# A change to a kernel

A Trainium2 kernel in Tile. Each change is traced through the code before it is run; then its result is given, and at the end why.

## The inputs

From the reference program:

~~~python
D_MODEL = 1024
BATCH = 1
SEQ = 1024
DEPTH = 1
D_PLE = 256
CONV_WIDTH = 4
NORM_EPS = 1e-6
RG_WIDTH = D_MODEL // 2
RG_BLOCKS = 8
RG_BLOCK = RG_WIDTH // RG_BLOCKS
RG_C = 8.0
GDN_HEADS = 8
GDN_DK = 128
GDN_DV = 128
GDN_KEY = GDN_HEADS * GDN_DK
GDN_VAL = GDN_HEADS * GDN_DV
GDN_CHUNK = 64
S5_WIDTH = D_MODEL // 2
S5_GROUP = 16
S5_GROUPS = S5_WIDTH // S5_GROUP
S5_STATE = 64
D_MIX = RG_WIDTH + GDN_VAL + S5_WIDTH
N_IN = 2 * RG_WIDTH + 2 * GDN_KEY + 2 * GDN_VAL + 2 * GDN_HEADS + 2 * S5_WIDTH
kernel_name = 'hymba_style_rglru_gdn_s5_hybrid'
_first_inputs = setup_inputs
_narrow_inputs = setup_inputs
~~~

The reference program's inputs, by name, type and shape:

~~~text
x: float32 [1, 1024, 1024]
p: float32 [1, 1, 1024, 256]
norm_g: float32 [1, 1024]
w_in: float32 [1, 1024, 6160]
rg_conv_w: float32 [1, 4, 512]
rg_conv_b: float32 [1, 512]
rg_w_a: float32 [1, 8, 64, 64]
rg_b_a: float32 [1, 512]
rg_w_x: float32 [1, 8, 64, 64]
rg_b_x: float32 [1, 512]
rg_lambda: float32 [1, 512]
gdn_conv_w: float32 [1, 4, 3072]
gdn_a_log: float32 [1, 8]
gdn_dt_bias: float32 [1, 8]
gdn_norm_g: float32 [1, 128]
s5_a_re: float32 [1, 32, 64]
s5_a_im: float32 [1, 32, 64]
s5_b_re: float32 [1, 32, 64, 16]
s5_b_im: float32 [1, 32, 64, 16]
s5_c_re: float32 [1, 32, 16, 64]
s5_c_im: float32 [1, 32, 16, 64]
s5_d: float32 [1, 512]
s5_log_dt: float32 [1, 32]
s5_w_glu: float32 [1, 512, 512]
s5_b_glu: float32 [1, 512]
w_out: float32 [1, 2048, 1024]
ple_norm_g: float32 [1, 1024]
ple_w_gate: float32 [1, 1024, 1024]
ple_w_proj: float32 [1, 256, 1024]
final_norm_g: float32 [1024]
~~~

## The kernel

This version passes the check below. Parts that the changes do not touch are left out, as marked.

~~~python
import math
from bisect import insort
from contextlib import ExitStack
from inspect import isgenerator
import numpy as np
import concourse.bacc as bacc
import concourse.bass as bass
import concourse.tile as tile
from concourse import bass_utils, mybir
F32 = mybir.dt.float32
F32R = mybir.dt.float32r
AF = mybir.ActivationFunctionType
ALU = mybir.AluOpType
PSUM = bass.MemoryType.PSUM
# ... lines 15 to 18 left out
P = 128
S = 1024
D = 1024
KB = D // P
NT = S // P
# ... lines 24 to 26 left out
SHARED = (3, 7)
SOLVE_G = 8
# ... lines 29 to 33 left out
        self.gen, self.lane, self.room, self.ready, self.prio, self.after, self.done = gen, lane, room, ready, prio, after, False
        self.name = gen.__name__
class Trunk:
# ... lines 37 to 40 left out
    PRIO = dict(squares=2, colsum=2, scale=2, split=2, drain=-1, save=-0.5, conv=1, gates=2, blocks=2, part_g=1, s5_out=1, shift=-1, k_post=1, q_post=1, v_post=-0.5, chain=1, chain_out=-1, finish=1, solve=1, levels=1, glu_prep=0.5, pre=1, glu_post=2, split_late=1, split_soon=-0.5, add=-0.5, ple_norm=2, s5_base=0.5, s5_tables=2, decay=2, decay_late=-1, wstream=-1, mstream=0.5)
    def __init__(self, tc, ins, out):
# ... lines 43 to 49 left out
        self.hleft, self.hdone, self.drains, self.cybusy, self.rawbusy = [KB, KB], set(), [], [], []
# ... lines 51 to 98 left out
    def account(self):
        code = self.nc.cur_bb.bb.instructions
        last = 0.0
        for ins in code[self.seen:]:
# ... lines 103 to 112 left out
            for w, t, r in acc:
                m = self.mem.get(t.name)
                if m is None:
                    m = self.mem[t.name] = {}
                    if hasattr(t, "tag"):
# ... lines 118 to 121 left out
                        old.append(t.name)
# ... lines 123 to 169 left out
    def fill(self, **kw):
# ... lines 171 to 174 left out
    def ps(self, pool, shape, reads=1):
        t = pool.tile(shape, F32, name=self.names[pool])
        self.open[t.name] = [pool, reads]
        return t
    def room(self, pool, n=1):
        return sum(p is pool for p, _ in self.open.values()) + n <= self.bufs[pool]
    def spawn(self, gen, lane, after=(), room=None, prio=None):
        t = Task(gen, lane, room, self.account(), self.PRIO.get(gen.__name__, 0) if prio is None else prio, tuple(after))
        self.tasks.append(t)
        self.tasks.sort(key=lambda z: z.prio)
        return t
    def step(self, t):
# ... lines 187 to 190 left out
        t.after = ()
        try:
            y = next(t.gen)
            if isinstance(y, tuple):
                t.lane, t.room = y
            else:
                t.lane, t.room = y or t.lane, None
        except StopIteration:
            t.done = True
# ... lines 200 to 202 left out
    def when(self, t):
        if not all(a.done for a in t.after):
            return None
        if t.room is not None and not (t.room() if callable(t.room) else self.room(t.room)):
            return None
        ready = max([t.ready] + [a.ready for a in t.after])
        e = {"v": DVE, "a": ACT, "g": POOL}.get(t.lane)
        return ready if e is None else max(ready, self.free.get(e, 0.0) - self.AHEAD[math.ceil(t.prio) + 1])
    def tick(self):
        self.account()
        side, go = 1, True
        while go:
            go = False
            for t in list(self.tasks):
                if t.lane == "pe" and not side:
                    continue
                w = self.when(t)
                if w is not None and w <= self.now:
                    side -= t.lane == "pe"
# ... lines 222 to 224 left out
    def wait(self, cond):
        while not cond():
            self.tick()
            if not cond():
                self.free[PE] = max(self.now, min(z for z in map(self.when, self.tasks) if z is not None))
    def need(self, *tasks):
        self.wait(lambda: all(t.done for t in tasks))
    def slot(self, tag, shape, name, dtype=F32):
        return self.wk.tile(shape, dtype, name=name, tag=tag, bufs=SLOTS[tag])
    def consts(self, pool):
# ... lines 235 to 237 left out
        nc.gpsimd.affine_select(out=c, in_=c, compare_op=ALU.not_equal, fill=1.0, base=0,
# ... lines 239 to 244 left out
        nc.gpsimd.affine_select(out=c, in_=self.ones, compare_op=ALU.is_ge, fill=0.0, base=0,
                                pattern=[[1, P]], channel_multiplier=-1)
        self.upper = c
    def load(self, pool, name, shape, src=None):
        t = pool.tile(shape, F32, name="c_" + name)
        self.nc.sync.dma_start(out=t, in_=self.i[name] if src is None else src)
# ... lines 251 to 273 left out
    def rstd_of(self, pool, ss, scale, eps, n, tag, bufs=2):
        x = pool.tile([P, n], F32, name=tag, bufs=bufs)
        self.nc.vector.tensor_scalar(out=x, in0=ss, scalar1=scale, scalar2=eps, op0=ALU.mult, op1=ALU.add)
        yield "v"
        return (yield from self.rsqrt(pool, x, n, tag, bufs))
# ... lines 279 to 282 left out
    def transpose_split(self, src, hi, lo, pool):
        nc = self.nc
        for q in range(2):
# ... lines 286 to 290 left out
            nc.scalar.copy(out=hi[:, ts], in_=pt)
            yield "v"
            nc.vector.tensor_tensor(out=lo[:, ts], in0=pt, in1=hi[:, ts].bitcast(F32), op=ALU.subtract)
    def norm_x(self, hpool, sp, startup, key):
# ... lines 295 to 298 left out
        H = [slice(0, 512), slice(512, 1024)]
        xt = [self.slot(tag, [P, S], "xt") for tag in ("dec", "dec", "AT", "AT", "raw", "raw", "qT", "qT")]
        there = {}
        for half in range(2):
# ... lines 303 to 314 left out
        def squares(half, box, sums):
            box.append(self.ps(self.psg, [P, 4, KB]))
            for k in range(KB):
# ... lines 318 to 320 left out
                sums.append(self.spawn(colsum(z, box[0], k), "pe", sums[-1:]))
# ... lines 322 to 325 left out
        def scale(half, box, sums):
            yield "v", lambda: len(sums) == KB and all(t.done for t in sums)
# ... lines 328 to 336 left out
            yield "pe", self.psg
            rb = self.ps(self.psg, [P, 512], KB)
            for t in range(4):
                self.mm(out=rb[:, t * P:(t + 1) * P], lhsT=r[:, t:t + 1].to_broadcast([P, P]), rhs=self.ident, start=True, stop=True)
            for k in range(KB):
                self.spawn(split(half, k, rb), "v")
        def split(half, k, rb):
            x, hi, lo = (z[:, H[half]] for z in (xt[k], self.hhi[:, k], self.hlo[:, k]))
# ... lines 345 to 351 stand in the diff
            self.hleft[half] -= 1
        for half in range(2):
            box, sums = [], []
            self.spawn(squares(half, box, sums), "a", room=lambda half=half: there[half, 0] <= self.now and self.room(self.psg))
            self.spawn(scale(half, box, sums), "v", room=lambda sums=sums: len(sums) == KB)
    def weight(self, key):
        nc = self.nc
        src, kb = (self.i["s5_w_glu"][key[1]], 4) if isinstance(key, tuple) else (self.i["w_blk"][key], KB)
        raw = self.wp.tile([P, kb, P], F32, name="wraw", bufs=1)
        nc.sync.dma_start(out=raw, in_=src)
        yield "a"
# ... lines 363 to 370 stand in the diff
    def take(self, key):
        self.need(self.wtask[key])
        if key in self.follow:
            self.fetch(self.follow[key])
        return self.wts.pop(key)
    def drain(self, ps, evac, half):
        r = evac(ps, half, slice(512 * half, 512 * half + 512))
        if isgenerator(r):
            yield from r
    def psum(self):
        self.need(*self.drains[-2:-1])
        return self.psp.tile([P, 512], F32, name="pp")
    def project(self, blk, evac, room=None, then=None):
        whi, wlo = self.take(blk)
        for half in range(2):
            sl = slice(512 * half, 512 * half + 512)
            ps = self.psum()
            n = 0
            for k in range(KB):
                self.wait(lambda: (half, k) in self.hdone)
                for w, h in ((whi, self.hhi), (whi, self.hlo), (wlo, self.hhi)):
                    self.fill(out=ps, lhsT=w[:, k, :], rhs=h[:, k, sl], start=(n == 0), stop=(n == 3 * KB - 1))
                    n += 1
            self.drains.append(self.spawn(self.drain(ps, evac, half), "a", self.drains[-1:], room))
            if then:
                then(half)
    def project_conv(self, blk, wconv, bias, act=None, after=()):
        nc = self.nc
        self.wait(lambda: all(z() for z in self.rawbusy[-2:-1]))
        raw = self.slot("raw", [P, 3 + S], "raw")
        self.rawbusy.append(lambda: all(t.done for t in out))
        y = self.slot("cy", [P, S], "cy")
# ... lines 403 to 408 stand in the diff
                yield
            if act:
                yield "a", lambda: all(t.done for t in after)
                yield from act(y, raw, sl)
        def evac(ps, half, sl):
# ... lines 414 to 426 stand in the diff
        nc = self.nc
        v = nc.vector
        raw = pool.tile([P, KB, 16], F32, name="baraw")
        nc.sync.dma_start(out=raw, in_=self.i["w_ba"])
# ... lines 431 to 436 left out
        nc.scalar.copy(out=wa[:, :, 0:16], in_=raw)
        nc.scalar.copy(out=wb[:, :, 0:16], in_=raw)
        nc.scalar.mul(out=wb[:, :, 16:32], in_=self.ones.rearrange("p (k c) -> p k c", k=KB), mul=0.0)
        yield "v"
        v.tensor_tensor(out=wa[:, :, 16:32], in0=raw, in1=wa[:, :, 0:16].bitcast(F32), op=ALU.subtract)
        bT = self.slot("kT", [32, S], "baT")
        for half in range(2):
            sl = slice(512 * half, 512 * half + 512)
            yield "pe", lambda: not self.hleft[half] and self.room(self.psa)
            ps = self.ps(self.psa, [32, 512])
# ... lines 447 to 454 left out
        ps = self.ps(self.psc, [P, NT, 32])
# ... lines 456 to 462 left out
        NZ = 68
        z = pool.tile([P, NZ], F32, name="spz")
        zh = z[:, :64].rearrange("p (h t) -> p h t", h=8)
        v.tensor_tensor(out=zh, in0=ba[:, :, 8:16].rearrange("p t h -> p h t"),
                        in1=dtb.unsqueeze(2).to_broadcast([P, 8, NT]), op=ALU.add)
        v.tensor_scalar(out=z[:, 64:68], in0=lam, scalar1=-1.0, scalar2=None, op0=ALU.mult)
        na = pool.tile([P, NZ], F32, name="spna")
        v.scalar_tensor_tensor(out=na, in0=z, scalar=-1.0, in1=z, op0=ALU.mult, op1=ALU.min)
        yield "a"
        e = pool.tile([P, NZ], F32, name="spe")
        nc.scalar.activation(out=e, in_=na, func=AF.Exp)
        ea = pool.tile([P, 8], F32, name="ea")
        nc.scalar.activation(out=ea, in_=alog, func=AF.Exp)
# ... lines 476 to 482 stand in the diff
        v.tensor_tensor(out=s, in0=e, in1=d, op=ALU.mult)
        s2 = pool.tile([P, NZ], F32, name="sps2")
        v.tensor_tensor(out=s2, in0=s, in1=s, op=ALU.mult)
        q = pool.tile([P, NZ], F32, name="spq")
# ... lines 487 to 493 left out
        sp = pool.tile([P, NZ], F32, name="sp")
        v.scalar_tensor_tensor(out=sp, in0=q, scalar=2.0, in1=z, op0=ALU.mult, op1=ALU.add)
        g = pool.tile([P, 8, NT], F32, name="gg")
        v.scalar_tensor_tensor(out=g, in0=sp[:, :64].rearrange("p (h t) -> p h t", h=8), scalar=-1.0,
                               in1=ea.unsqueeze(2).to_broadcast([P, 8, NT]), op0=ALU.mult, op1=ALU.mult)
        self.rsc = keep.tile([P, 4], F32, name="rsc")
        self.rsc2 = keep.tile([P, 4], F32, name="rsc2")
        v.tensor_scalar(out=self.rsc, in0=sp[:, 64:68], scalar1=4.0, scalar2=None, op0=ALU.mult)
        v.tensor_scalar(out=self.rsc2, in0=sp[:, 64:68], scalar1=-8.0, scalar2=None, op0=ALU.mult)
        self.beta = keep.tile([P, 64], F32, name="beta")
        v.tensor_scalar(out=self.beta.rearrange("p (h t) -> p h t", h=8), in0=th.rearrange("p t h -> p h t"),
                        scalar1=0.5, scalar2=0.5, op0=ALU.mult, op1=ALU.add)
        gf = g.rearrange("p h t -> p (h t)")
        yield "pe", self.psc
        ps = self.ps(self.psc, [P, 2, 64], 3)
# ... lines 509 to 515 stand in the diff
        yield "a"
        self.egl = keep.tile([P, 64], F32, name="egl")
        nc.scalar.activation(out=self.egl, in_=ps[:, 1, :], func=AF.Exp)
        self.ekd = keep.tile([P, 64], F32, name="ekd")
        nc.scalar.activation(out=self.ekd, in_=df, func=AF.Exp)
        self.egc = keep.tile([P, 64], F32, name="egc")
        nc.scalar.activation(out=self.egc, in_=gc, func=AF.Exp)
        yield "pe", self.psc
        pt = self.ps(self.psc, [64, P])
        self.tr(out=pt, in_=gc, identity=self.ident)
        yield "v"
        self.negc = keep.tile([P, 64], F32, name="negc")
        v.tensor_scalar(out=self.negc, in0=self.egc, scalar1=-1.0, scalar2=None, op0=ALU.mult)
        gr = pool.tile([64, P], F32, name="gr")
        v.tensor_copy(out=gr, in_=pt)
# ... lines 531 to 555 stand in the diff
            self.rw = self.slot("XT", [P, 2, 4, P], "rw")
            nc.gpsimd.memset(self.rw, 0.0)
            yield "d"
            for n, nm in enumerate(("rg_w_a", "rg_w_x")):
                for b in range(2):
# ... lines 561 to 563 left out
    def rg_tile(self, i, after):
        xr, raw, cv = self.project_conv(i, self.rcw[:, i, :], self.rcb[:, i:i + 1])
        box = []
        t = self.spawn(self.rg_post(i, xr, box), "pe", after=cv + after, room=self.psa)
        self.cybusy = [t]
        return t, box
    def rg_gate(self, i, box):
        sg = self.slot("sz", [P, S], "rsg")
        self.project(4 + i, lambda ps, half, sl: self.nc.scalar.activation(out=sg[:, sl], in_=ps, func=AF.Silu))
        box.extend((self.drains[-1], sg))
    def rg_post(self, i, xr, box):
# ... lines 575 to 577 left out
        H = [slice(0, 512), slice(512, 1024)]
        for w in range(2):
            ps = []
            for half in range(2):
                yield "pe", self.psa
                ps.append(self.ps(self.psa, [P, 512]))
                self.mm(out=ps[half], lhsT=self.rw[:, w, i, :], rhs=xr[:, H[half]], start=True, stop=True)
            for half in range(2):
                yield "a"
                nc.scalar.activation(out=(r, gi)[w][:, H[half]], in_=ps[half], func=AF.Sigmoid,
                                     bias=(self.rba, self.rbx)[w][:, i:i + 1])
        yield "a"
        T = self.slot("sz", [P, S], "rT")
        nc.scalar.activation(out=T, in_=r, func=AF.Tanh, scale=self.rsc[:, i:i + 1])
        yield "v"
        nc.vector.tensor_tensor(out=gi, in0=gi, in1=xr, op=ALU.mult)
        yield "a"
        nc.scalar.activation(out=r, in_=r, func=AF.Exp, scale=self.rsc2[:, i:i + 1])
# ... lines 596 to 607 stand in the diff
        nc.vector.tensor_tensor(out=T, in0=T, in1=gi, op=ALU.mult)
        yield
        nc.vector.tensor_tensor_scan(out=r, data0=om, data1=T, initial=0.0, op0=ALU.mult, op1=ALU.add)
        yield "v", lambda: box and box[0].done
        sg = box[1]
# ... lines 613 to 615 left out
    def exp_acc(self, T, x):
        nc = self.nc
        v = nc.vector
        xx = T("x")
        v.tensor_scalar(out=xx, in0=x, scalar1=-87.0, scalar2=None, op0=ALU.max)
        k = T("k")
# ... lines 622 to 625 left out
        th = T("t")
        yield "a"
        nc.scalar.activation(out=th, in_=xx, func=AF.Tanh, scale=0.5)
# ... lines 629 to 631 left out
        q = T("q")
        v.scalar_tensor_tensor(out=q, in0=th, scalar=2.0, in1=xx, op0=ALU.mult, op1=ALU.mult)
        e2 = T("e").bitcast(mybir.dt.int32)
        v.tensor_scalar(out=e2, in0=k, scalar1=127.0, scalar2=8388608.0, op0=ALU.add, op1=ALU.mult)
        e2 = e2.bitcast(F32)
        ex = T("ex")
        v.scalar_tensor_tensor(out=ex, in0=q, scalar=1.0, in1=e2, op0=ALU.add, op1=ALU.mult)
        return ex, q, e2
    def cmul(self, eng, outr, outi, ar, ai, br, bi, t1, t2):
# ... lines 641 to 644 left out
        tt(out=outr, in0=outr, in1=t1, op=ALU.subtract)
        tt(out=outi, in0=ar, in1=bi, op=m)
        tt(out=outi, in0=outi, in1=t2, op=ALU.add)
    def s5_base(self, keep, pool):
# ... lines 649 to 657 left out
        T = lambda n: small[:, next(free), :]
        wide = pool.tile([P, 32, 28], F32, name="s_w", bufs=1)
        yield "v"
        dt, _, _ = yield from self.exp_acc(T, ldt)
        yield
        ar, b = T("s_ar"), T("s_b")
        v.tensor_tensor(out=ar, in0=are, in1=dt, op=m)
        v.tensor_tensor(out=b, in0=aim, in1=dt, op=m)
        er, q, e2 = yield from self.exp_acc(T, ar)
        yield
        em = T("s_em")
        v.tensor_tensor(out=em, in0=q, in1=e2, op=m)
        v.scalar_tensor_tensor(out=em, in0=e2, scalar=-1.0, in1=em, op0=ALU.add, op1=ALU.add)
        k = T("s_k")
# ... lines 672 to 677 left out
        sn, shf = T("s_sn"), T("s_sh")
        yield "a", lambda: not self.hleft[GATE]
        nc.scalar.activation(out=sn, in_=b, func=AF.Sin)
        nc.scalar.activation(out=shf, in_=b, func=AF.Sin, scale=0.5)
        yield "v"
        v.tensor_tensor(out=shf, in0=shf, in1=shf, op=m)
        cs = T("s_cs")
        v.tensor_scalar(out=cs, in0=shf, scalar1=-2.0, scalar2=1.0, op0=m, op1=ALU.add)
        yield
        re, im, t1, t2 = T("s_re"), T("s_im"), T("s_t1"), T("s_t2")
# ... lines 688 to 690 left out
        den = T("s_den")
# ... lines 692 to 699 left out
        kr = keep.tile(sh, F32, name="s_kr")
        ki = keep.tile(sh, F32, name="s_ki")
# ... lines 702 to 704 left out
        v.tensor_tensor(out=t1, in0=t1, in1=t2, op=ALU.subtract)
# ... lines 706 to 714 left out
        for n in (1, 2, 4):
            bc = lambda a: a[:, :, n:n + 1].to_broadcast([P, 32, n])
# ... lines 717 to 719 left out
        K = lambda n, w: keep.tile(sh + [w], F32, name=n)
        Aq, Bq, Ag, Bg = K("s_Aq", 8), K("s_Bq", 8), K("s_Ag", 9), K("s_Bg", 9)
# ... lines 722 to 732 left out
        cpy(Ag[H0], pr[H0])
        ng(Ag[H1], pi[H1])
        ng(Bg[H0], pi[H0])
        ng(Bg[H1], pr[H1])
        self.s5p = (Aq, Bq, Ag, Bg)
        c8, s8 = keep.tile(sh, F32, name="s_c8"), keep.tile(sh, F32, name="s_s8")
        R8 = keep.tile(sh, F32, name="s_R8")
# ... lines 740 to 742 left out
        for _ in range(3):
# ... lines 744 to 746 left out
            v.tensor_tensor(out=c8, in0=c8, in1=t1, op=ALU.subtract)
# ... lines 748 to 751 left out
    def s5_tables(self, i, pool, tabs):
# ... lines 753 to 760 left out
        bre, bim, cre, cim, br, bi, G0 = (w[:, z] for z in range(7))
# ... lines 762 to 764 left out
        G = self.slot("kT", [P, 8, 8, 16], "s_G")
        kr, ki = (a[:, gs].unsqueeze(2).to_broadcast(sh) for a in self.s5k)
        Aq, Bq, Ag, Bg = (a[:, gs, :] for a in self.s5p)
        def outer(o, tt, a, x, b, y, n, eng):
            s4 = [P, 8, n, 16]
            xa = lambda z: z.unsqueeze(2).to_broadcast(s4)
            aa = lambda z: z.unsqueeze(3).to_broadcast(s4)
            eng.tensor_tensor(out=o, in0=xa(x), in1=aa(a), op=m)
            yield
            eng.tensor_tensor(out=tt, in0=xa(y), in1=aa(b), op=m)
            yield
            eng.tensor_tensor(out=o, in0=o, in1=tt, op=ALU.add)
# ... lines 777 to 789 stand in the diff
        Qf = Q.rearrange("p g j c -> p g (j c)")
        Gf = G.rearrange("p g l o -> p g (l o)")
        for q in range(2):
            pool_ = (self.psc, self.pso)[q]
# ... lines 794 to 807 left out
        while n < P:
            bc = lambda a: a[:, :, n - 1:n].to_broadcast([P, 8, n])
# ... lines 810 to 813 left out
        for q in range(2):
            pool_ = (self.psc, self.pso)[q]
            yield "pe", lambda: part.done and part.ready <= self.now and self.room(pool_)
            pt = self.ps(pool_, [16, 4, P])
            for k in range(4):
                gg = 4 * q + k
                self.mm(out=pt[:, k, 0:16], lhsT=Qf[:, gg, 112:128], rhs=G0[:, gg, :], start=True, stop=True)
# ... lines 821 to 827 left out
    def s5_in(self, i, tables, tabs, box, outs):
        sh = [P, 8, P]
        uP = self.slot("vn", sh, "s_uP")
        self.project(40 + i, lambda ps, half, sl: self.nc.scalar.copy(
            out=uP[:, :, 64 * half:64 * half + 64], in_=ps.rearrange("p (c j) -> p j c", j=8)))
        t = self.spawn(self.s5_post(i, uP, tabs), "d", tables + self.drains[-1:])
        outs.append(self.spawn(self.s5_out(i, uP, box), "d", outs[-1:] + [t], lambda: len(box) > 0))
        return t
    def s5_gate(self, i):
        nc = self.nc
        self.wait(lambda: all(z() for z in self.rawbusy[-2:-1]))
        sg = self.slot("raw", [P, 8, P], "s_sg")
        self.project(44 + i, lambda ps, half, sl: nc.scalar.activation(
# ... lines 841 to 844 left out
        sv = self.spawn(save_sg(), "d", self.drains[-1:])
        self.rawbusy.append(lambda: sv.done)
    def s5_post(self, i, uP, tabs):
# ... lines 848 to 859 left out
        def shift():
# ... lines 861 to 864 left out
                if j == 3:
                    yield
            self.shifted.add(i)
        shifted = self.spawn(shift(), "g")
        V = self.slot("on", sh, "s_V")
# ... lines 870 to 877 stand in the diff
            yield "a"
            nc.scalar.copy(out=V[:, G4[q], :], in_=pt)
            yield "v"
            v.tensor_tensor(out=t1[:, G4[q], :], in0=pt, in1=C[:, G4[q], :], op=m)
# ... lines 882 to 890 left out
        for gg in range(8):
            v.tensor_tensor_scan(out=Z[:, gg, :], data0=R8[:, gg:gg + 1].to_broadcast([P, P]), data1=t1[:, gg, :],
# ... lines 893 to 901 left out
        v.tensor_tensor(out=X[:, :, 1:], in0=Z[:, :, :P - 1], in1=C[:, :, :P - 1], op=m)
        yield
        v.tensor_tensor(out=Zs, in0=Zs, in1=Sn, op=m)
        yield
# ... lines 906 to 913 stand in the diff
                self.mm(out=pt[:, k, :], lhsT=Gf[:, gg, :], rhs=X[:, gg, :], start=False, stop=True)
            yield "a"
            nc.scalar.copy(out=Y[:, G4[q], :], in_=pt)
        yield "d"
# ... lines 918 to 931 left out
    def gdn_setup(self, cp):
        self.gcw = self.load(cp, "gdn_conv_w", [P, 24, 4])
        self.gng = self.load(cp, "gdn_norm_g", [P, 1])
# ... lines 935 to 945 left out
    def k_proj(self, h):
        nc, d = self.nc, self.hd[h]
        kT = d["kT"] = self.slot("kT", [P, S], "kT")
        def act(y, raw, sl):
            nc.scalar.activation(out=kT[:, sl], in_=y[:, sl], func=AF.Silu)
            yield
        y, raw, cv = self.project_conv(16 + h, self.gcw[:, 8 + h, :], None, act, self.posts[:3] if h < 2 else self.posts)
        d["k"] = self.spawn(self.k_post(h, cv), "d", after=cv[:1] + [self.decays[h]] + ([self.hd[h - 3]["levels"]] if h >= 3 else []))
    def sums(self, src, cv):
        nc = self.nc
        ss = self.tiny.tile([P, NT], F32, name="ss", bufs=2)
        for q in range(2):
            yield "pe", lambda: cv[q].done and cv[q].ready <= self.now and self.room(self.psg)
            pt = self.ps(self.psg, [P, 4, P], 4)
# ... lines 960 to 969 left out
    def k_post(self, h, cv):
# ... lines 971 to 973 left out
        dec = yield from self.load_dec(h)
        ss = self.tiny.tile([P, NT], F32, name="kss", bufs=2)
        AT = d["AT"] = self.slot("AT", [P, NT, P], "AT")
        yield "pe", lambda: cv[1].done and cv[1].ready <= self.now and self.room(self.psg, 2)
        pts = [self.ps(self.psg, [P, 4, P], 8) for _ in range(2)]
        for q, pt in enumerate(pts):
# ... lines 980 to 990 left out
        r = yield from self.rsqrt(self.tiny, ss, NT, "kr")
# ... lines 992 to 996 left out
        for q, pt in enumerate(pts):
# ... lines 998 to 1009 left out
    def solve(self, h0):
# ... lines 1011 to 1016 left out
        nc.gpsimd.affine_select(out=W, in_=W, compare_op=ALU.not_equal, fill=1.0, base=0,
                                pattern=[[1, 32], [-1, 32]], channel_multiplier=0)
        tmp = self.gp.tile([64, 256], F32, name="sT", bufs=1)
        e, lane = (nc.gpsimd, "g") if h0 >= SOLVE_G else (nc.vector, "v")
        yield lane
        for j in range(31):
            n, m = j + 1, 31 - j
            tv = tmp[:, :n * m].rearrange("p (c i) -> p c i", c=n)
            e.tensor_tensor(out=tv, in0=W[:, :n, j:j + 1].to_broadcast([64, n, m]),
                                    in1=A[:, j:j + 1, j + 1:].to_broadcast([64, n, m]), op=ALU.mult)
            yield
            e.tensor_tensor(out=W[:, :n, j + 1:], in0=W[:, :n, j + 1:], in1=tv, op=ALU.subtract)
# ... lines 1029 to 1031 left out
    def q_proj(self, h):
        nc, d = self.nc, self.hd[h]
        qT = d["qT"] = self.slot("qT", [P, S], "qT")
        def act(y, raw, sl):
            nc.scalar.activation(out=qT[:, sl], in_=y[:, sl], func=AF.Silu)
            yield
        y, raw, cv = self.project_conv(8 + h, self.gcw[:, h, :], None, act)
        d["q"] = self.spawn(self.q_post(h, cv), "d", after=cv[:1] + [d["k"]])
    def q_post(self, h, cv):
        nc, d = self.nc, self.hd[h]
        dec = yield from self.load_dec(h)
        ps = yield from self.sums(d["qT"], cv)
# ... lines 1044 to 1046 left out
        for q in range(2):
            yield "pe", self.psg
            pt = self.ps(self.psg, [P, 4, P])
# ... lines 1050 to 1053 left out
    def v_proj(self, h):
        nc, d = self.nc, self.hd[h]
        def act(y, raw, sl):
            nc.scalar.activation(out=y[:, sl], in_=y[:, sl], func=AF.Silu)
            yield
        y, raw, cv = self.project_conv(24 + h, self.gcw[:, 16 + h, :], None, act)
        d["v"] = self.spawn(self.v_post(h, y), "pe", after=cv + [d["k"]], room=self.psg)
        self.cybusy = [d["v"]]
    def v_post(self, h, y):
        nc, d = self.nc, self.hd[h]
        vn = d["vn"] = self.slot("vn", [P, NT, P], "vn")
        for q in range(2):
            pt = self.ps(self.psg, [P, 4, P])
# ... lines 1067 to 1069 left out
            nc.vector.tensor_tensor(out=vn[:, ts, :], in0=pt, in1=d["sk"][:, ts].unsqueeze(2).to_broadcast([P, 4, P]),
                                    op=ALU.mult)
            if q == 0:
                yield "pe", self.psg
    def z_proj(self, h):
        nc, d = self.nc, self.hd[h]
        sz = d["sz"] = self.slot("sz", [P, S], "sz")
        self.project(32 + h, lambda ps, half, sl: nc.scalar.activation(out=sz[:, sl], in_=ps, func=AF.Silu))
        d["z"] = self.drains[-1]
    def levels(self, h):
# ... lines 1080 to 1095 left out
        yield "pe", self.psa
        ps = self.ps(self.psa, [P, NT, 32], 2)
# ... lines 1098 to 1105 left out
        yield "pe", self.psa
        ps = self.ps(self.psa, [P, NT, 32], 3)
# ... lines 1108 to 1116 left out
        yield "pe", self.psa
        ps = self.ps(self.psa, [P, NT, 64])
# ... lines 1119 to 1123 left out
        yield "pe", self.psa
        ps = self.ps(self.psa, [P, NT, 64])
# ... lines 1126 to 1129 left out
    def chain(self, h):
# ... lines 1131 to 1136 left out
        for t in range(NT):
# ... lines 1138 to 1146 left out
            if t < NT - 1:
                pk = self.ps(self.psa, [P, P])
                self.tr(out=pk, in_=kT[:, sl], identity=self.ident)
            if t:
# ... lines 1151 to 1155 left out
                a.activation(out=oi, in_=po[:, 1, :], func=AF.Copy, scale=self.egc[:, hc:hc + 1])
            if t < NT - 1:
                kd = gp.tile([P, P], F32, name="kd", bufs=2)
                a.activation(out=kd, in_=pk, func=AF.Copy, scale=self.ekd[:, hc:hc + 1])
# ... lines 1160 to 1179 left out
            yield "pe", lambda: self.room(self.psc) and self.room(self.pso) and self.room(self.psa)
# ... lines 1181 to 1191 left out
    def finish(self, h):
# ... lines 1193 to 1198 left out
        r = yield from self.rsqrt(gp, r, NT, "or")
        szv = sz.rearrange("p (t i) -> p t i", t=NT)
        for q in range(2):
            yield "v"
            ts = slice(4 * q, 4 * q + 4)
            v.tensor_tensor(out=on[:, ts, :], in0=on[:, ts, :], in1=r[:, ts].unsqueeze(2).to_broadcast([P, 4, P]),
                            op=ALU.mult)
            yield "pe", self.psa
            pt = self.ps(self.psa, [P, 4, P])
# ... lines 1208 to 1213 left out
    def gdn(self, zs):
        hd = self.hd
        for h in range(HEADS):
            d = hd[h]
            prev = [hd[h - 1]["chain"]] if h else []
            d["chain"] = self.spawn(self.chain(h), "pe", [d["levels"], d["q"], d["v"]] + prev,
                                    lambda: self.room(self.psc) and self.room(self.pso) and self.room(self.psa))
# ... lines 1221 to 1237 left out
    def mm3(self, ps, pairs):
        n, last = 0, 3 * len(pairs) - 1
        for (ah, al), (bh, bl) in pairs:
            for l, r in ((ah, bh), (ah, bl), (al, bh)):
                self.fill(out=ps, lhsT=l, rhs=r, start=(n == 0), stop=(n == last))
                n += 1
    def glu_prep(self, zs):
        nc = self.nc
        for k, (ta, tb) in enumerate((("kT", "kT"), ("sA", "sW"), ("vn", "XT"), ("qT", "AQ"))):
            yield "d", lambda: self.decs < SLOTS["dec"] and (self.hd[7]["solve"], self.hd[6]["chain"])[k > 1].done
# ... lines 1248 to 1251 left out
            hi, lo = self.slot(ta, [P, S], "gzh", F32R), self.slot(tb, [P, S], "gzl", F32R)
            nc.scalar.copy(out=hi, in_=z)
            yield "v"
            nc.vector.tensor_tensor(out=lo, in0=z, in1=hi.bitcast(F32), op=ALU.subtract)
            self.decs -= 1
            zs.append((hi, lo))
    def glu(self, zs, bg):
        nc = self.nc
        def pre(i, box):
# ... lines 1261 to 1266 left out
            box.append(g)
# ... lines 1268 to 1272 left out
        for i in range(4):
# ... lines 1274 to 1280 left out
            for half in range(2):
# ... lines 1282 to 1284 left out
                self.drains.append(self.spawn(self.drain(ps, lambda ps, half, sl, i=i, sig=sig: nc.scalar.activation(
                    out=sig[:, :, 4 * half:4 * half + 4].rearrange("p c j -> p j c"),
                    in_=ps.rearrange("p (j c) -> p j c", c=P), func=AF.Sigmoid, bias=bg[:, i:i + 1]), half), "a", self.drains[-1:]))
            t.append(self.spawn(glu_post(i, sig, box), "v", self.drains[-1:] + [pr]))
        return t
    def ple_proj(self):
        nc = self.nc
        self.ppd = self.dram.tile([S, D], F32, name="ppd")
        H = [slice(0, 512), slice(512, 1024)]
# ... lines 1294 to 1297 left out
            for k in range(2):
                raws[n, k] = self.slot("kT", [P, S], "praw")
                a, b = next(tags)
                hl[n, k] = self.slot(a, [P, S], "ph", F32R), self.slot(b, [P, S], "pl", F32R)
# ... lines 1302 to 1308 stand in the diff
        for half, n in ((0, 0), (0, 1), (1, 1), (1, 0)):
            for k in range(2):
                nc.sync.dma_start(out=raws[n, k][:, H[half]], in_=self.i[src[n]][k * P:(k + 1) * P, H[half]])
                parts[half, n, k] = self.spawn(part(half, n, k), "a")
# ... lines 1313 to 1321 left out
        n, banks = 0, (self.psp, self.psa, self.psc, self.psp, self.psa, self.pso)
        for g, nh in ((0, 0), (0, 1), (1, 0), (1, 1)):
            self.need(*(parts[z, m, k] for k in range(2) for z, m in ((g, 0), (nh, 1))))
            for t in range(4 * g, 4 * g + 4):
                tl = slice(t * P, (t + 1) * P)
                if t % 2 == 0:
                    self.need(*self.drains[-3:-2])
                    o = self.slot("AQ", [P, 2, 512], "po")
                pool = banks[n % len(banks)]
                self.need(*self.drains[-len(banks):1 - len(banks)])
                if pool is self.psp:
                    ps = self.psp.tile([P, 512], F32, name="pp")
                else:
                    self.wait(lambda: self.room(pool))
# ... lines 1336 to 1338 left out
                self.drains.append(self.spawn(save(ps, t, nh, o), "a", self.drains[-1:]))
                n += 1
    def wstream(self):
        nc = self.nc
        items = [("o", nh, k) for nh in range(2) for k in self.korder] + [("g", n2, k) for n2 in range(2) for k in range(KB)]
        for n, key in enumerate(items):
            yield "d", lambda: self.wused + 16 > n and n < len(self.ws) + 2
            w = self.i["w_out" if key[0] == "o" else "ple_w_gate"]
            raw = self.slot("raw", [P, 512], "wsr")
            nc.sync.dma_start(out=raw, in_=w[key[2] * P:(key[2] + 1) * P, 512 * key[1]:512 * key[1] + 512])
            hl = self.fr.tile([P, 2, 512], F32R, name="ws", bufs=16)
            self.spawn(self.split_late(raw, hl, key, self.ws, nc.gpsimd), "a")
    def split_late(self, raw, hl, key, store, e):
        nc = self.nc
        nc.scalar.copy(out=hl[:, 0, :], in_=raw)
        yield "v" if e is nc.vector else "g"
        e.tensor_tensor(out=hl[:, 1, :], in0=raw, in1=hl[:, 0, :].bitcast(F32), op=ALU.subtract)
        store[key] = hl
    def mstream(self):
        nc = self.nc
        n = 0
        for nh in range(2):
            for g in range(2):
                for k in self.korder:
                    yield "d", lambda: self.mused + 3 > n and n < len(self.ms) + 2 and (k != 4 + HEADS - 1 or self.hd[HEADS - 1]["fin"].done)
                    raw = self.slot("dec", [P, 512], "mr")
                    nc.sync.dma_start(out=raw, in_=self.mix[k, :, 512 * g:512 * g + 512])
                    m = self.slot("AT", [P, 2, 512], "mhl", F32R)
                    self.spawn(self.split_late(raw, m, (nh, g, k), self.ms, nc.vector), "a", prio=self.PRIO["split_soon"])
# ... lines 1368 to 1371 left out
    def out_proj(self):
        nc = self.nc
        self.h = [self.slot(t, [P, D], "h") for t in ("qT", "qT", "AQ", "AQ", "vn", "vn", "XT", "XT")]
        sets = [[(self.psp, "pp")] * 2 + [(self.psg, "pg")] * 2,
                [(self.psa, "pg")] * 2 + [(self.psc, "pc"), (self.pso, "po")]]
# ... lines 1377 to 1388 left out
        for nh in range(2):
            sl = slice(512 * nh, 512 * nh + 512)
            for g in range(2):
# ... lines 1392 to 1395 left out
                for ki, k in enumerate(self.korder):
                    w = self.until(self.ws, ("o", nh, k))
                    m = self.until(self.ms, (nh, g, k))
                    for t in range(4):
                        tl = slice(t * P, (t + 1) * P)
                        for z, (a, b) in enumerate(((0, 0), (0, 1), (1, 0))):
                            self.fill(out=ps[t], lhsT=m[:, a, tl], rhs=w[:, b, :], start=(ki == 0 and z == 0),
# ... lines 1403 to 1405 left out
                for t in range(4):
                    adds.append(self.spawn(add(4 * g + t, sl, ps[t], nh), "d", adds[-1:]))
# ... lines 1408 to 1411 left out
    def ple_norm(self, t):
# ... lines 1413 to 1418 left out
        r = yield from self.rstd_of(sp, ss, 1.0 / D, EPS, 1, "fr")
        yield
        nc.vector.scalar_tensor_tensor(out=hs, in0=ht, scalar=r, in1=self.plg, op0=ALU.mult, op1=ALU.mult)
    def ple_transpose(self, t):
# ... lines 1423 to 1425 left out
        yield from self.transpose_split(self.hs[t], th, tlo, self.psg)
# ... lines 1427 to 1437 left out
    def ple(self, sp):
        nc = self.nc
        def fetch(t, box):
            pp = self.slot("dec", [P, D], "fpp")
            nc.sync.dma_start(out=pp, in_=self.ppd[t * P:(t + 1) * P, :])
            box.append(pp)
            yield
        def gated(t, gt, box, sl):
            e, lane = (nc.vector, "v") if t == NT - 1 else (nc.gpsimd, "g")
            yield lane
# ... lines 1448 to 1456 left out
        def post(t, ss2, box):
# ... lines 1458 to 1460 left out
            r2 = yield from self.rstd_of(sp, r2, 1.0 / D, EPS, 1, "fr2")
# ... lines 1462 to 1464 left out
            else:
                nc.vector.tensor_scalar(out=ht[:, :512], in0=box[0][:, :512], scalar1=r2[:, 0:1], scalar2=None, op0=ALU.mult)
                nc.scalar.activation(out=ht[:, 512:], in_=box[0][:, 512:], func=AF.Copy, scale=r2[:, 0:1])
# ... lines 1468 to 1471 left out
        for t in range(NT):
# ... lines 1473 to 1482 left out
            for n2 in range(2):
# ... lines 1484 to 1487 left out
                self.drains.append(self.spawn(self.drain(ps, lambda ps, half, sl, gt=gt: nc.scalar.activation(
                    out=gt[:, sl], in_=ps, func=AF.Sigmoid), n2), "a", self.drains[-1:]))
                parts.append(self.spawn(gated(t, gt, (box, ss2), sl), "d", [f] + self.drains[-1:]))
            posts.append(self.spawn(post(t, ss2, box), "v", parts))
# ... lines 1492 to 1494 left out
    def build(self):
        tc, nc = self.tc, self.nc
        with ExitStack() as st:
            E = st.enter_context
# ... lines 1499 to 1501 left out
            cp = E(tc.tile_pool(name="const", bufs=1))
            self.tiny = cp
            self.wk = E(tc.tile_pool(name="wk", bufs=1))
            self.consts(cp)
            self.psp = E(tc.tile_pool(name="psp", bufs=2, space=PSUM))
            self.psg = E(tc.tile_pool(name="psg", bufs=2, space=PSUM))
            self.psa = E(tc.tile_pool(name="psa", bufs=2, space=PSUM))
# ... lines 1509 to 1511 left out
            self.wp = E(tc.tile_pool(name="wp", bufs=2, side="right"))
            hp = hst.enter_context(tc.tile_pool(name="hn", bufs=1, side="right"))
            self.names = {self.psp: "pp", self.psg: "pg", self.psa: "pg", self.psc: "pc", self.pso: "po"}
            self.bufs = {self.psp: 2, self.psg: 2, self.psa: 2, self.psc: 1, self.pso: 1}
# ... lines 1516 to 1525 left out
            with ExitStack() as s5s:
                s5k = s5s.enter_context(tc.tile_pool(name="s5k", bufs=1))
                p1 = s5s.enter_context(tc.tile_pool(name="p1s", bufs=1))
                sbs = ExitStack()
                sb = sbs.enter_context(tc.tile_pool(name="s0", bufs=1))
                base = self.spawn(self.s5_base(s5k, p1), "d")
# ... lines 1532 to 1543 left out
                for kind, i in ORDER:
# ... lines 1545 to 1555 left out
                    else:
                        self.need(*last)
                        self.rg_gate(i, gate)
                        if i == 0:
                            self.need(g, base)
                            sbs.close()
                            box.append(s5s.enter_context(tc.tile_pool(name="s5y", bufs=1)))
# ... lines 1563 to 1571 left out
            with tc.tile_pool(name="gdn", bufs=1) as self.gp:
# ... lines 1573 to 1639 left out
~~~

## The check

Each version is built for the chip and then run in the instruction-level simulator with its race detector on. The run must end, and the outputs must be finite and agree with the reference within bounds. A version can fail by a data race, a semaphore race, a deadlock, NaN or inf, wrong values, a read of memory that it has not written, or a refusal by the build. The simulator fills memory that was never written with NaN and refuses most reads of bytes that still belong to an earlier tile. Tile gives a tile its slot at its first write; tiles of one tag take their slots in the order in which the code first writes them, while other ready work may be reordered; a deadlock over slots is found when the kernel is built.

## Change 1, to the kernel above

~~~diff
--- before.py
+++ after.py
@@ -345,7 +345,7 @@
             nc.vector.scalar_tensor_tensor(out=x, in0=x, scalar=g[:, k:k + 1], in1=rb, op0=ALU.mult, op1=ALU.mult)
             yield "a"
             nc.scalar.copy(out=hi, in_=x)
-            e, lane = (nc.gpsimd, "g") if k in SHARED else (nc.vector, "v")
+            e, lane = nc.vector, "v"
             yield lane
             e.tensor_tensor(out=lo, in0=x, in1=hi.bitcast(F32), op=ALU.subtract)
             self.hdone.add((half, k))
@@ -363,8 +363,8 @@
         hi = self.wp.tile([P, kb, P], F32R, name="whi")
         lo = self.wp.tile([P, kb, P], F32R, name="wlo")
         nc.scalar.copy(out=hi, in_=raw)
-        yield "g"
-        nc.gpsimd.tensor_tensor(out=lo, in0=raw, in1=hi.bitcast(F32), op=ALU.subtract)
+        yield "v"
+        nc.vector.tensor_tensor(out=lo, in0=raw, in1=hi.bitcast(F32), op=ALU.subtract)
         self.wts[key] = hi, lo
     def fetch(self, key):
         self.wtask[key] = self.spawn(self.weight(key), "d")
@@ -403,6 +403,10 @@
         busy, out = self.cybusy, []
         def conv(half):
             sl = slice(512 * half, 512 * half + 512)
+            yield "a", lambda: all(t.done for t in busy)
+            nc.scalar.activation(out=y[:, sl], in_=raw[:, 3 + sl.start:3 + sl.stop], func=AF.Identity, scale=wconv[:, 3:4],
+                                 bias=0.0 if bias is None else bias)
+            yield "v"
             for j in (2, 1, 0):
                 nc.vector.scalar_tensor_tensor(out=y[:, sl], in0=raw[:, j + sl.start:j + sl.stop], scalar=wconv[:, j:j + 1],
                                                in1=y[:, sl], op0=ALU.mult, op1=ALU.add)
@@ -414,13 +418,8 @@
             if half == 0:
                 nc.gpsimd.memset(raw[:, :3], 0.0)
             nc.scalar.copy(out=raw[:, 3 + 512 * half:3 + 512 * half + 512], in_=ps)
-            yield
-            if bias is None:
-                nc.scalar.activation(out=y[:, sl], in_=ps, func=AF.Identity, scale=wconv[:, 3:4])
-            else:
-                nc.scalar.activation(out=y[:, sl], in_=ps, func=AF.Identity, scale=wconv[:, 3:4], bias=bias)
-        self.project(blk, evac, lambda: not self.hleft[1] and all(t.done for t in busy),
-                     lambda half: out.append(self.spawn(conv(half), "v", self.drains[-1:])))
+        self.project(blk, evac, lambda: not self.hleft[1],
+                     lambda half: out.append(self.spawn(conv(half), "d", self.drains[-1:])))
         self.cybusy = list(out)
         return y, raw, out
     def gates(self, pool, keep):
@@ -476,7 +475,7 @@
         th = pool.tile([P, NT, 8], F32, name="bth")
         nc.scalar.activation(out=th, in_=ba[:, :, 0:8], func=AF.Tanh, scale=0.5)
         yield "v"
-        d = pool.tile([P, NZ], F32, name="spd")
+        d = na
         v.tensor_scalar(out=d, in0=e, scalar1=2.0, scalar2=None, op0=ALU.add)
         v.reciprocal(out=d, in_=d)
         s = pool.tile([P, NZ], F32, name="sps")
@@ -509,7 +508,7 @@
         self.mm(out=ps[:, 0, :], lhsT=self.upper, rhs=gf, start=True, stop=True)
         self.mm(out=ps[:, 1, :], lhsT=self.ones, rhs=gf, start=True, stop=True)
         yield "v"
-        gc = keep.tile([P, 64], F32, name="gc")
+        gc = pool.tile([P, 64], F32, name="gc")
         v.tensor_copy(out=gc, in_=ps[:, 0, :])
         df = pool.tile([P, 64], F32, name="gdf")
         v.tensor_tensor(out=df, in0=ps[:, 1, :], in1=gc, op=ALU.subtract)
@@ -531,25 +530,29 @@
         yield "d"
         self.grow = self.dram.tile([HEADS, S], F32, name="grow")
         nc.sync.dma_start(out=self.grow.rearrange("h (t i) -> (h t) i", t=NT), in_=gr)
-        self.gc = gc
+        self.ngc = keep.tile([P, 64], F32, name="ngc")
+        nc.vector.tensor_scalar(out=self.ngc, in0=gc, scalar1=-1.0, scalar2=None, op0=ALU.mult)
     def decay(self, h):
         nc = self.nc
         gb = self.slot("sz", [P, NT, P], "gcb")
         nc.sync.dma_start(out=gb.rearrange("p t i -> p (t i)"), in_=self.grow[h].partition_broadcast(P))
+        yield "a"
+        for t in range(NT):
+            c = h * NT + t
+            nc.scalar.activation(out=gb[:, t, :], in_=gb[:, t, :], func=AF.Exp, bias=self.ngc[:, c:c + 1])
+            if t % 4 == 3:
+                yield
         yield "g"
-        nc.gpsimd.tensor_tensor(out=gb, in0=gb, in1=self.gc[:, h * NT:(h + 1) * NT].unsqueeze(2).to_broadcast([P, NT, P]),
-                                op=ALU.subtract)
-        yield
-        nc.gpsimd.affine_select(out=gb, in_=gb, compare_op=ALU.is_ge, fill=-1e4, base=0,
+        nc.gpsimd.affine_select(out=gb, in_=gb, compare_op=ALU.is_ge, fill=0.0, base=0,
                                 pattern=[[0, NT], [1, P]], channel_multiplier=-1)
-        yield "a"
-        nc.scalar.activation(out=gb, in_=gb, func=AF.Exp)
         yield "d"
         nc.sync.dma_start(out=self.dec[h], in_=gb.rearrange("p t i -> p (t i)"))
     def rg_setup(self, cp):
         nc = self.nc
         self.rcw = self.load(cp, "rg_conv_w", [P, 4, 4])
         self.rcb = self.load(cp, "rg_conv_b", [P, 4])
+        self.least = cp.tile([P, 1], F32, name="least")
+        nc.gpsimd.memset(self.least, 1e-30)
         self.rba = self.load(cp, "rg_b_a", [P, 4])
         self.rbx = self.load(cp, "rg_b_x", [P, 4])
         def blocks():
@@ -596,12 +599,10 @@
         yield "v"
         om = xr
         nc.vector.scalar_tensor_tensor(out=om, in0=r, scalar=1.0, in1=T, op0=ALU.add, op1=ALU.mult)
-        yield "v"
-        nc.vector.tensor_scalar(out=T, in0=T, scalar1=1e-30, scalar2=None, op0=ALU.max)
-        yield "g"
-        nc.gpsimd.tensor_scalar(out=om, in0=om, scalar1=-1.0, scalar2=1.0, op0=ALU.mult, op1=ALU.add)
         yield "a"
-        nc.scalar.activation(out=T, in_=T, func=AF.Sqrt)
+        nc.scalar.activation(out=T, in_=T, func=AF.Sqrt, bias=self.least)
+        yield
+        nc.scalar.activation(out=om, in_=om, func=AF.Identity, scale=-1.0, bias=1.0)
         yield "v"
         nc.vector.scalar_tensor_tensor(out=T, in0=r, scalar=1.0, in1=T, op0=ALU.add, op1=ALU.mult)
         yield
@@ -777,13 +778,13 @@
             yield
         def part_g():
             u = self.slot("AT", [P, 8, 8, 16], "s_tmg")
-            yield from outer(G, u, Ag[:, :, 1:9], cre, Bg[:, :, 1:9], cim, 8, g)
-            yield from outer(G0.unsqueeze(2), u[:, :, 0:1, :], Ag[:, :, 0:1], cre, Bg[:, :, 0:1], cim, 1, g)
+            yield from outer(G, u, Ag[:, :, 1:9], cre, Bg[:, :, 1:9], cim, 8, v)
+            yield from outer(G0.unsqueeze(2), u[:, :, 0:1, :], Ag[:, :, 0:1], cre, Bg[:, :, 0:1], cim, 1, v)
         self.cmul(v, br, bi, bre, bim, kr, ki, t[:, :, 0, :], t[:, :, 1, :])
         yield
         q = outer(Q, t, Aq, br, Bq, bi, 8, v)
         next(q)
-        part = self.spawn(part_g(), "g", room=lambda: i == 0 or i - 1 in self.shifted)
+        part = self.spawn(part_g(), "v", room=lambda: i == 0 or i - 1 in self.shifted)
         yield
         yield from q
         QT = self.slot("kT", [P, 8, P], "s_QT")
@@ -870,8 +871,8 @@
         t1 = self.slot("sA", sh, "s_V1")
         G4 = [slice(0, 4), slice(4, 8)]
         for q in range(2):
-            yield "pe", self.psg
-            pt = self.ps(self.psg, [P, 4, P], 2)
+            yield "pe", lambda: self.room(self.psg) or self.room(self.psa)
+            pt = self.ps(self.psg if self.room(self.psg) else self.psa, [P, 4, P], 2)
             for k in range(4):
                 gg = 4 * q + k
                 self.mm(out=pt[:, k, :], lhsT=QT[:, gg, :], rhs=U[:, gg, :], start=True, stop=True)
@@ -906,8 +907,8 @@
         v.tensor_tensor(out=X[:, :, 1:], in0=X[:, :, 1:], in1=Zs[:, :, :P - 1], op=ALU.subtract)
         Y = self.slot("sW", sh, "s_Y")
         for q in range(2):
-            yield "pe", lambda: shifted.done and self.room(self.psg)
-            pt = self.ps(self.psg, [P, 4, P])
+            yield "pe", lambda: shifted.done and (self.room(self.psg) or self.room(self.psa))
+            pt = self.ps(self.psg if self.room(self.psg) else self.psa, [P, 4, P])
             for k in range(4):
                 gg = 4 * q + k
                 self.mm(out=pt[:, k, :], lhsT=MT[:, gg, :], rhs=U[:, gg, :], start=True, stop=False)
@@ -1302,7 +1303,7 @@
         def part(half, n, k):
             r, (hi, lo) = raws[n, k][:, H[half]], (z[:, H[half]] for z in hl[n, k])
             nc.scalar.copy(out=hi, in_=r)
-            e, lane = (nc.gpsimd, "g") if half else (nc.vector, "v")
+            e, lane = nc.vector, "v"
             yield lane
             e.tensor_tensor(out=lo, in0=r, in1=hi.bitcast(F32), op=ALU.subtract)
         parts = {}
~~~

### Trace

1. The hunks, in order.
 a. `split`: the `lo` subtraction moves to VectorE for every `k`; buffers `xt`, `hhi`, `hlo`.
 b. `weight`: `lo` moves from GpSimd to VectorE; tiles `wraw`, `whi`, `wlo`.
 c. `project_conv`: the tap-3 product leaves the drain, reads `raw` instead of PSUM, and sits at the head of `conv`; the wait on `busy` goes with it. Tags `raw`, `cy`, PSUM `pp`.
 d. `gates`: `d = na`; `gc` moves from `keep` to `pool`; `self.gc` becomes `self.ngc`.
 e. `decay`: eight ACT Exp with bias, then the mask with fill 0; tag `sz`.
 f. `rg_setup` and `rg_post`: `least` is a bias of Sqrt; `om` is finished on ACT.
 g. `s5_tables`: `part_g` goes to VectorE.
 h. `s5_post`: PSUM tiles come from `psg` or `psa`.
 i. `ple_proj`: `part` always uses VectorE.

2. Hunks a, b and i. Each has SBUF F32 inputs and an F32R output. The same VectorE form stands in `glu_prep`, and in `transpose_split` with `in0` in PSUM. All inputs start at partition 0, so the two-quadrant hazard does not arise. `hi` is written by `nc.scalar.copy` before the `yield`, and Tile orders the read. `self.wts[key]` is still set after `lo`. These close.

3. Hunk c, indices. Half 0: the drain writes `raw[:, 3:515]` and GpSimd writes `raw[:, :3]`. `conv(0)` reads 3:515 for the product, then 2:514, 1:513 and 0:512. Half 1: the drain writes 515:1027 and the taps read 515:1027 down to 512:1024. Columns 512:515 come from drain 0, and drain 1 is spawned after drain 0. Each `conv` has `self.drains[-1:]` as `after`; `then(half)` runs just after that half's drain is appended, so this is the right drain. Every byte is written before it is read. Tap 3 at output column c is `raw[3+c]`, the same value that `ps` held, so the values agree.

4. Hunk c, Python mechanics. `evac` has no `yield` now and returns None; `drain` tests `isgenerator(r)`, so it ends normally. `conv` is spawned in lane "d"; its first step gives `("a", lambda)`, which `step` unpacks to a lane and room, and `when` calls the room. `yield "v"` clears it. `busy` is bound before `self.cybusy = list(out)`, so no conv waits on itself.

5. Can the later wait form a cycle, or let `cy` be overwritten? Formerly the drain waited on `busy` and the conv waited on the drain; now the conv waits on both. The prerequisites for `conv.done` therefore include nothing new, while drains have fewer. The first write of `y` for block n is in `conv`, after every task in `busy` is done. For a v block that is `v_post`, for an RG block `rg_post`, otherwise the previous convs, `act` included. So the accesses of the previous `y` are issued before the new tile's first write, even with one slot. The two convs of one block write disjoint columns.

6. Does an earlier drain break `raw`? Block n first waits on `self.rawbusy[-2:-1]`, the entry of the `raw` user before last: a block's convs or, from `s5_gate`, the save `sv`. A block's list `out` is filled by both `then` calls before `project` returned. Block n-1 may still be waiting on `busy`, so two tiles live, which is what that wait already allowed. The startup `xt` tiles in `raw` are covered by the retained `not self.hleft[1]`. The spawn point of `wstream`, the late user of `raw`, is left out.

7. Hunk d. `na` is read by ACT to make `e`; `d` then overwrites it after `yield "v"` with a read of `e`, so the write follows that read by data. The printed later lines use `e`, `s`, `q` and `z`, not `na`; lines 487 to 493 are left out. `gc` is read by the transpose, `df`, `egc` and `ngc`, all within `gates`. `sbs.close()` comes after `self.need(g, base)`; which pool `gates` receives is left out. `ngc` is written there in `keep` and read in `decay` under that name. Space: `pool` loses 68 floats and gains 64, while `keep` trades equal sizes.

8. Hunk e, values. Formerly each element was `grow[t*128+i] - gc[p, h*8+t]`. Now c = h*8+t gives the same column: t=0 gives column 8h, t=7 gives 8h+7. The bias is `-gc`, a legal [P,1] fp32 SBUF operand, and ACT computes `func(scale*in+bias)`. The eight slices fill all of `gb`. The mask keeps i - p >= 0, including the diagonal where exp is 1, and gives 0 elsewhere, as exp(-1e4) did.

9. Can Exp overflow before the mask? For i < p the exponent is `gc_i - gc_p`, which is nonnegative because `g` is minus softplus times exp(alog). It accumulates over up to 127 steps, and past about 88.7 fp32 gives inf. Formerly these positions were pushed to -1e4 first. Now `affine_select` replaces exactly the elements with i < p by the constant 0.0, so a selection carries no inf onward. Intermediate inf needs a mean decay near 0.7 per step, and the input ranges for `alog` and `dtb` are left out. This stays open as a possible inf on the way; it does not show in the output through a select.

10. Hunk f. `T` is tanh of sigmoid times `rsc`, which is 4 times a softplus, so it is nonnegative and the sum with 1e-30 is positive; at T=0 the root is 1e-15 as before, and for ordinary T 1e-30 vanishes. The VectorE write of `om` reads T before Sqrt overwrites it, in issue order, with Tile tracking the hazard. `om` becomes 1 - om with scale -1 and bias 1.0, matching the removed GpSimd line. `least` is memset in `rg_setup` beside the loads of `rcw`, and 4 bytes per partition hardly grow `cp`. The Trainium skill's ScalarE page allows scale and bias as immediates or per-partition operands. How the builder turns bias 1.0 into an operand is not shown.

11. Hunk g. `outer` with `v` uses the same operand shapes: 8x8x16 for G, 8x1x16 for G0. Scratch `u` is separate from `t`, so the interleaved Q and G work does not share scratch. The room on `self.shifted` is kept, and matmuls on G0 still wait for `part.done`. Closed.

12. Hunk h. `[P, 4, P]` is 2048 bytes, one bank, in either pool, and `k_post`'s neighbours use that shape in `psa` in `finish`. The pool is chosen in the same step that tested the room, with no task between. The read count 2 matches the copy and the multiply; for Y, one copy. Could holding `psa` block `rg_post`, which holds one tile and asks for another? Each S5 tile is released by its own reads, which await no further PSUM slot, so that closes. The matmul pair with `start=True` then `start=False` per `k` is unchanged.

13. Weighing. No race or missing write was found; the moved waits only loosen the drains. The riskiest new access is the Exp over unmasked elements; the line closing it for outputs is `affine_select` with `fill=0.0`. Ranked behind a pass are an inf on the way there, if the check objects to it or the data reach that range, and then an unseen slot order in `raw`. The forecast is a pass.

Verdict before the run: it passes the check (chance of passing: 72 in 100).

### Result

The version produced NaN or inf.

~~~text
NonfiniteError: dt.float32@gcb_2513_set:[[1024, 128], [1, 128]]_acted has 6447 nonfinite elements, 39.349365234375%
~~~

## Trying a fix

Step 9 found this fault: in `decay`, the unmasked Exp into `gb` (named `gcb`) overflows where i < p. The message's 128 by 128 slice has 16384 elements, of which 6447 (39.349%) are nonfinite. The check rejects them before `affine_select`, so the mask must precede Exp.

~~~diff
--- before.py
+++ after.py
@@ -537,4 +537,7 @@
         gb = self.slot("sz", [P, NT, P], "gcb")
         nc.sync.dma_start(out=gb.rearrange("p t i -> p (t i)"), in_=self.grow[h].partition_broadcast(P))
+        yield "g"
+        nc.gpsimd.affine_select(out=gb, in_=gb, compare_op=ALU.is_ge, fill=-1e30, base=0,
+                                pattern=[[0, NT], [1, P]], channel_multiplier=-1)
         yield "a"
         for t in range(NT):
@@ -543,7 +546,4 @@
             if t % 4 == 3:
                 yield
-        yield "g"
-        nc.gpsimd.affine_select(out=gb, in_=gb, compare_op=ALU.is_ge, fill=0.0, base=0,
-                                pattern=[[0, NT], [1, P]], channel_multiplier=-1)
         yield "d"
         nc.sync.dma_start(out=self.dec[h], in_=gb.rearrange("p t i -> p (t i)"))
~~~

Every masked element enters Exp as -1e30, which the positive bias cannot lift, and gives 0. Kept elements have exponents at or below zero, apart from rounding. The fused bias on ACT stays, and no tile or instruction is added, so space totals hold. The remaining risk is a fault later in the run that the first one hid, such as wrong values or slot order; a pass is likely. Chance of passing: 85 in 100.

The patched version passed the check.

The pass confirms that masking before Exp removes the rejected values, and that the rest of the change meets the check as a whole; no hunk was tested alone, and the patched version was not run on a chip. This cures the overflow and keeps the ACT bias, but Exp again waits for the select. "the mask must precede Exp" is too strong: bounding the exponent before Exp would do too.

## Why change 1 failed

The check lists NaN or inf as a failure beside its demand for finite outputs, and the message shows that an intermediate counts. Before the change, `fill=-1e4` came ahead of Exp and kept the growing exponents below the diagonal out of it.

The checker objects; on a chip (not run) the later `fill=0.0` would replace exactly that triangle, if the select ignores its input as `fill` indicates.

The trace in hindsight. Step 9 found the mechanism and left it open, looking only to the output: "This stays open as a possible inf on the way; it does not show in the output through a select." The check lists NaN or inf apart from finite outputs, so a later select could not be relied on to close it. Step 13 called `fill=0.0` the line closing it for outputs and ranked an inf on the way first among the faults, but still forecast a pass; that forecast was false.

Step 9's 0.7 per step (88.7 / 127) is only the threshold for the farthest pair. A uniform decay reaching back to 15 steps would make 113 x 114 / 2 = 6441 elements overflow, close to 6447, so in that slice the decay is nearer 6 per step. The removed order in the diff was the printed warning: `fill=-1e4` stood before Exp. Step 8 compared only final values.

The `raw` slot order, ranked second in step 13, is untouched by the repair, and the patched version passed.

To carry over. When a mask moves from before an Exp to after it, ask whether the exponent can overflow on the elements still to be masked. Under a check that rejects inf on the way, the later select does not excuse an overflow, so mask or bound such exponents before Exp.
